# A change to a kernel

A Trainium2 kernel in raw Bass. Each change is traced through the code before it is run; then its result is given, and at the end why.

## The inputs

From the reference program:

~~~python
D_MODEL = 1024
BATCH = 1
SEQ = 512
DEPTH = 1
GRID_W = 64
CTX_LEN = 256
MIX_WIDTH = D_MODEL
POOL_WIDTH = MIX_WIDTH // 2
N_POOL_GROUPS = 4
POOL_GROUP_DIM = POOL_WIDTH // N_POOL_GROUPS
POOL_WINDOWS = (2, 4, 8, 16)
ATTN_WIDTH = MIX_WIDTH - POOL_WIDTH
N_HEADS = 8
HEAD_DIM = ATTN_WIDTH // N_HEADS
NA_KH = 8
NA_KW = 16
NA_QB = 16
NA_KB = 32
NA_NCB = GRID_W // NA_QB
D_FF = 4 * D_MODEL
N_MOD = 6
EPS = 1e-6
N_MEM = 256
MLA_HEADS = 4
QK_NOPE = 128
QK_ROPE = 64
QK_HEAD = QK_NOPE + QK_ROPE
V_HEAD = 128
Q_LORA = 384
KV_LORA = 256
ROPE_THETA = 10000.0
Q_BLOCK = 128
HG_HEADS = 4
HG_DK = 128
HG_DV = 128
HG_CHUNK = 64
MEM_HEADS = 4
MEM_HEAD_DIM = 128
MLA_WIDTH = MLA_HEADS * V_HEAD
HG_KWIDTH = HG_HEADS * HG_DK
HG_WIDTH = HG_HEADS * HG_DV
MEM_WIDTH = MEM_HEADS * MEM_HEAD_DIM
MIX_WIDTH_2 = MLA_WIDTH + HG_WIDTH + MEM_WIDTH
D_FF_2 = -(-8 * D_MODEL // (3 * 256)) * 256
IN_WIDTH = Q_LORA + KV_LORA + QK_ROPE + 2 * HG_KWIDTH + 2 * HG_WIDTH + MEM_WIDTH
def setup_inputs(seed=0):
    out = dict(first_inputs(seed))
    for name, value in second_inputs(seed + 1).items():
        if name != "x":
            out[name + "_2"] = value
    return out
def setup_inputs(seed=0):
    import zlib
    import numpy as np
    out = dict(_drawn_inputs(seed))
    spreads = {}
    factors = {'rpb': 8.0,
     'q_a_norm_2': 3.98,
     'mla_q_norm_2': 4.108,
     'mla_k_norm_2': 4.073,
     'hg_lb_logits_2': 8.0,
     'hg_out_norm_2': 4.307,
     'mem_q_norm_2': 3.57,
     'mla_out_norm_2': 3.622,
     'mem_out_norm_2': 3.83,
     'norm_ffn_2': 2.766}
    for name, (base, spread) in spreads.items():
        noise = np.random.default_rng([zlib.crc32(name.encode()), seed]).standard_normal(out[name].shape)
        drawn = base * np.exp(spread * noise) if base else spread * noise
        out[name] = __import__('jax').numpy.asarray(drawn.astype(out[name].dtype))
    for name, factor in factors.items():
        out[name] = (out[name] * factor).astype(out[name].dtype)
    return out
~~~

## The kernel

This version passes the check below. Parts that the changes do not touch are left out, as marked.

~~~python
import itertools
from collections import namedtuple
import numpy as np
import concourse.bass as bass
from concourse import mybir
F32 = mybir.dt.float32
F32R = mybir.dt.float32r
U8 = mybir.dt.uint8
I32 = mybir.dt.int32
ALU = mybir.AluOpType
ACT = mybir.ActivationFunctionType
AX = mybir.AxisListType.X
EPS = 1e-6
NEG = -1e30
NRAW = 4
NHL = 3
CB = 8
# ... lines 18 to 20 left out
    at = 0
# ... lines 22 to 30 left out
O_ID, O_PERM, O_NA, O_CAUSAL, O_INVF, NCST = 0, 128, 256, 1024, 1152, 1153
WIDE = {"w_in": (12, 16), "w_mem_kv_2": (4, 8), "w_in_2": (14, 18), "w_ukv_2": (4, 8)}
HALF = {"w_mlp_out": 16, "w_down_2": 11, "w_out_2": 4}
def plan_weights():
    plan = []
    def tile(name, m, ks, raw=False):
        plan.extend((name, k, m, raw) for k in ks)
    def wide(name, m0, ks):
        plan.extend((name, k, m0 + j, False) for k in ks for j in range(4))
    def group(tiles, ks):
        plan.extend((name, k, m, False) for k in ks for name, m in tiles)
    late = iter([(sec, k) for sec in range(2, 6) for k in range(8)])
    def mod_rows():
        sec, k = next(late)
        plan.extend(("w_mod", k, 8 * sec + j, True) for j in range(8))
# ... lines 46 to 61 stand in the diff
        tile("w_out", m, range(8))
    group([("w_mem_kv_2", m) for m in range(4)], range(8))
    wide("w_mem_kv_2", 4, range(8))
    for half in range(2):
        if half == 0:
            group([("w_mlp_in", m) for m in range(4)], range(8))
        for m in range(4 if half == 0 else 0, 16):
            tile("w_mlp_in", 16 * half + m, range(8))
        for m in range(8):
            if half == 0:
                mod_rows()
# ... lines 73 to 89 left out
    for half in range(2):
# ... lines 91 to 103 left out
def _wide(name, m):
    lo, hi = WIDE.get(name, (0, 0))
# ... lines 106 to 108 left out
    for at, b in enumerate(PLAN):
# ... lines 110 to 115 left out
    for at, b in enumerate(PLAN):
# ... lines 117 to 124 left out
PLACE, SPLIT, COUNT, RAISED, ROWS = _tables()
SPLIT_AT = list(SPLIT)
def done(name, k, m):
    return COUNT[PLACE[name, k, m]]
# ... lines 129 to 132 left out
def reach(name, k, m, chunks=NHL):
    n, c = number(name, k, m), PLACE[name, k, m] // CB
    return sum(SPLIT_AT[i] < c + NRAW for i in range(min(n + chunks, len(SPLIT))))
class Queue:
    def __init__(self, engine):
        self.engine, self.met = engine, {}
    def wait_ge(self, sem, value):
        if value > self.met.get(sem.name, 0):
            self.engine.wait_ge(sem, value)
            self.met[sem.name] = value
SIGNALS = (
    "raw0 raw1 raw2 raw3 vec_in xq0_in xq1_in ident_in ctx_in cst_in pool_in xn_in bias0_in bias1_in vo_in mem_in "
# ... lines 145 to 151 stand in the diff
    "scores biased top expd recip scaled turned turned_sb weighed attended "
    "mix y y_sq m_sq k_mem v_mem post xt_sum "
    "mk_sq mk_n relu relu_sq y_half y_full lb_v lb_a "
    "post2 add2_v add2_g f_raw sig gate kk q_raw q_silu qk masks angle trig vt_a vt_v "
    "r0_mm r0_cp r0_px r0_v r0_ex r0_a r0_g r1_mm r1_cp r1_px r1_v r1_ex r1_a r1_g "
    "mq mq_sq mq_n gg om_n gg_silu gg_n "
    "lat qp qp_sq qp_g kg k_sq kg_g rope_mm rope qn qn_sq q_n kn kn_sq k_n col col_sb vl_mm vl_a vl_v "
    "mix2_hi mix2 part x2_s x2 ga silu_g gm gu x_out"
).split()
Signals = namedtuple("Signals", SIGNALS)
def before(**stages):
# ... lines 163 to 170 stand in the diff
REST = before(h1=4, hc=4, hm=4, h2=4)
LO = before(b=32, h3=8, lat=5, ml=4, h4=8, fb=22)
ROOTS = ("x ctx mem mix pre_mlp mk0 mk1 mk2 mk3 post_mlp h3 mq0 mq1 mq2 mq3 hg0 hg1 hg2 hg3 lq lk q0 q1 q2 q3 "
         "k0 k1 k2 k3 om ol ffn").split()
# ... lines 175 to 179 left out
def summed(name):
    return SUMMED.index(name) + 1
# ... lines 182 to 199 left out
    of, n = {}, 0
# ... lines 201 to 211 left out
    for half in range(2):
# ... lines 213 to 223 left out
    for half in range(2):
# ... lines 225 to 228 left out
BANK = _banks()
def build(nc, xt, xn, ctxt, memt, pos, wall, vec, cst, invc, hmask, rpbw, poolw, out):
    s = Signals(*[nc.alloc_semaphore(f"s_{n}") for n in SIGNALS])
    raw_in = (s.raw0, s.raw1, s.raw2, s.raw3)
    bias_in = (s.bias0_in, s.bias1_in)
    mask_in = (s.mask0_in, s.mask1_in)
    K = 1024
    base = 16512
    def at(name, offset, shape, dt=F32):
        return nc.alloc_sbuf_tensor_at(name, shape, dt, offset=base + offset)
    xT = at("xT", 0, [128, 8, 512])
    hH = at("hH", 16 * K, [128, 8, 512], F32R)
    hL = at("hL", 32 * K, [128, 8, 512], F32R)
    raw = [at("raw", (48 + 4 * i) * K, [128, CB * 128]) for i in range(NRAW)]
    wH = [at("wH", (64 + 4 * i) * K, [128, CB * 128], F32R) for i in range(NHL)]
    wL = [at("wL", (76 + 4 * i) * K, [128, CB * 128], F32R) for i in range(NHL)]
    tm = [at("tmp", (88 + 2 * i) * K, [128, 512]) for i in range(4)]
    rs = [at("rs", (96 + 2 * i) * K, [128, 512]) for i in range(2)]
    acc = [at("acc", (100 + 2 * i) * K, [128, 512]) for i in range(2)]
# ... lines 248 to 250 left out
    ones = at("ones", t0 + 5312, [128, 128])
    mod = at("mod", t0 + 5824, [128, 48, 2])
    coef = at("coef", t0 + 6208, [128, 5, 8])
# ... lines 254 to 256 left out
    R = t0 + 6656
# ... lines 258 to 261 left out
    hcH = at("hcH", R, [128, 8, 256], F32R)
    hcL = at("hcL", R + 8 * K, [128, 8, 256], F32R)
# ... lines 264 to 266 left out
    kT = at("kT", R + 32 * K, [128, 4, 512])
    kcT = at("kcT", R + 40 * K, [128, 4, 256])
    vO = at("vO", R + 44 * K, [128, 3, 512])
    vC = at("vC", R + 50 * K, [128, 2, 512])
# ... lines 271 to 277 stand in the diff
    bra = [at("bra", Q + 2880 * i, [128, 720]) for i in range(2)]
    bms = [at("bms", Q + 5760 + 3 * K * i, [128, 3, 256]) for i in range(2)]
    P1 = [at("P", Q + 11904 + 2 * K * i, [128, 512]) for i in range(3)]
    PT1 = [at("PTs", Q + 18048 + 2 * K * i, [128, 512]) for i in range(2)]
# ... lines 282 to 325 left out
    bank = [nc.alloc_psum_tensor(f"bank{i}", [128, 512], F32)[:, :] for i in range(8)]
    STAT = bank[7]
# ... lines 328 to 335 left out
    ident = cs[:, O_ID:O_ID + 128]
    perm = cs[:, O_PERM:O_PERM + 128]
    cc = vcs("cc")
# ... lines 339 to 353 left out
    def tensor_program():
        pe = Queue(nc.tensor)
        matmul, transpose = nc.tensor.matmul, nc.tensor.transpose
        freed = [None] * 8
        def claim(b):
            if freed[b]:
                pe.wait_ge(*freed[b])
            return bank[b]
        def weights(name, k, m, width=1):
# ... lines 363 to 365 left out
            lo, hi = p % CB * 128, (p % CB + width) * 128
# ... lines 367 to 371 left out
        def tile(name, m, ks, outs, part=None):
            for n, k in enumerate(ks):
                if part is not None and n not in part:
                    continue
                w_h, w_l, raise_ = weights(name, k, m)
                for o, x in outs:
                    x_h, x_l, sem, value = x(k)
                    pe.wait_ge(sem, value)
                    mm = products(o, w_h, w_l, x_h, x_l, n == 0, n == len(ks) - 1)
                if raise_:
                    mm.then_inc(s.product, 1)
        def group(tiles, ks, x, outs, beside=None):
            for n, k in enumerate(ks):
                x_h, x_l, sem, value = x(k)
                pe.wait_ge(sem, value)
                for (name, m), o in zip(tiles, outs):
                    w_h, w_l, raise_ = weights(name, k, m)
                    mm = products(o, w_h, w_l, x_h, x_l, n == 0, n == len(ks) - 1)
                    if raise_:
                        mm.then_inc(s.product, 1)
                if beside is not None:
                    beside(k)
        def rows(name, m0, ks, tokens, outs, beside=None):
            for n, k in enumerate(ks):
                w_h, w_l, raise_ = weights(name, k, m0, 4)
                for x, o in zip(tokens, outs):
# ... lines 398 to 401 left out
                    mm = matmul(o, x_l, w_h, start=False, stop=n == len(ks) - 1)
                if raise_:
                    mm.then_inc(s.product, 1)
                if beside is not None:
                    beside(k)
        def statistic(name, parts, n=512):
            o = claim(7)
            for i, (sq, lo, hi) in enumerate(parts):
                mm = matmul(o[:, 0:n], ones[lo:hi, :], sq, start=i == 0, stop=i == len(parts) - 1)
            mm.then_inc(s.summed, 1)
            freed[7] = s.root, logged(name)
        def scores(a, i, parts):
            o = claim(a.sc(i))
            for lhsT, rhs, c0, c1, first, last in parts:
                mm = matmul(o[:, c0:c1], lhsT, rhs, start=first, stop=last)
            mm.then_inc(s.scores, 1)
            freed[a.sc(i)] = s.expd, a.base + i + 1
        def turn(a, i):
            o = claim(a.pt(i))
            pe.wait_ge(s.scaled, a.base + i + 1)
            for c in range(0, a.w(i), 128):
                mm = transpose(o[:, c:c + 128], a.P[i % 3][:, c:c + 128], ident)
            mm.then_inc(s.turned, 1)
            freed[a.pt(i)] = s.turned_sb, a.base + i + 1
        def weigh(a, i, o, values):
            pe.wait_ge(s.turned_sb, a.base + i + 1)
            for n, v in enumerate(values):
                mm = matmul(o, v, a.PT[i % 2][:, 128 * n:128 * n + 128], start=n == 0, stop=n == len(values) - 1)
# ... lines 430 to 448 stand in the diff
            o = claim(7)
            pe.wait_ge(s.mod_acc, 8 * (sec - 1))
            for j in range(8):
# ... lines 452 to 486 stand in the diff
            freed[b] = s.k, 2 * (m - 8) + 1
            freed[b2] = s.k, 2 * (m - 8) + 2
            g = m - 8
            o = claim(b3)
            pe.wait_ge(s.pooled, POOL_STEPS[g])
            pe.wait_ge(s.pool_in, 32)
# ... lines 493 to 499 stand in the diff
                    for i in range(n)]
        outs = [claim(i) for i in range(6)]
        rows("w_in", 12, range(8), tokens(hH, hL, X1, 4) + tokens(hcH, hcL, XC, 2), outs, first_values)
# ... lines 503 to 526 left out
        for i in range(near.n + 3):
            if i < near.n:
                near_scores(i)
            if 0 <= i - 2 < near.n:
# ... lines 531 to 537 stand in the diff
        group([("w_out", m) for m in range(4)], range(8), MX, [claim(BANK["w_out", m]) for m in range(4)])
        for m in range(4):
            freed[BANK["w_out", m]] = s.y_sq, m + 1
        for m in range(4, 8):
            tile("w_out", m, range(8), [(claim(BANK["w_out", m]), MX)])
            freed[BANK["w_out", m]] = s.y_sq, m + 1
            if m == 5:
                pe.wait_ge(s.add_v, ADD_V.m + 7)
                statistic("mem", [(acc[1][:, 0:256], 0, 128)], 256)
        def XM(k):
            return hmH[:, k, :], hmL[:, k, :], s.rest_g if k % 2 else s.rest_v, REST.hm + k // 2 + 1
        def mixer_statistic(k):
            if k == 1:
                pe.wait_ge(s.add_g, ADD_G.y + 7)
# ... lines 552 to 556 left out
        outs = [claim(BANK["mem_v", i]) for i in range(2)]
        sums = claim(7)
        def residual_sums(k):
            pe.wait_ge(s.sq, SQ.xt + k + 1)
            matmul(sums, ones[:, :], tm[2 + k % 2][:, :], start=k == 0, stop=k == 7).then_inc(s.xt_sum, 1)
        rows("w_mem_kv_2", 4, range(8), tokens(hmH, hmL, XM, 2), outs, residual_sums)
        freed[7] = s.root, logged("pre_mlp")
# ... lines 564 to 567 left out
        for half in range(2):
# ... lines 569 to 593 left out
        group(fs, range(8), X3, [claim(BANK[t]) for t in fs])
# ... lines 595 to 609 left out
        def recurrence(which):
            ee, aa, px = EE[which], AA[which], PX[which]
            for n, h in enumerate((which, which + 2)):
                mm0, cp0, g0, v0, a0 = 11 * n, 8 * n, 10 * n, 5 * n, 3 * n
                def level(j, lhs, rhs):
                    b = next(ring)
                    o = claim(b)
                    for c in range(4):
                        d = slice(128 * c, 128 * c + 128)
                        mm = matmul(o[:, d], lhs[:, d], rhs[:, d], start=True, stop=True)
# ... lines 620 to 637 left out
                for c in range(3):
                    mm = transpose(o[:, 128 * c:128 * c + 128], ek[:, 128 * c:128 * c + 128], ident)
# ... lines 640 to 647 left out
                for c in range(3):
                    d = slice(128 * c, 128 * c + 128)
                    mm = matmul(o[:, d], ek[:, d], vt[:, c, 128 * h:128 * h + 128], start=True, stop=True)
# ... lines 651 to 657 left out
                for c in range(4):
                    d = slice(128 * c, 128 * c + 128)
                    mm = matmul(o[:, d], vt[:, c, 128 * h:128 * h + 128], aa[:, d], start=True, stop=c == 0)
                    if c:
                        mm = matmul(o[:, d], px[:, 0, 128 * (c - 1):128 * c], eq[:, d], start=False, stop=True)
# ... lines 663 to 690 left out
        def value_rows(n):
            outs = [claim(BANK["vl", 2 * n + i]) for i in range(2)]
            for k in range(2):
# ... lines 694 to 696 left out
                for i, o in enumerate(outs):
                    t = slice(256 * n + 128 * i, 256 * n + 128 * i + 128)
                    mm = products(o, x_h[:, t], x_l[:, t], w_h, w_l, k == 0, k == 1)
# ... lines 700 to 710 left out
        def dense(d):
# ... lines 712 to 729 left out
            elif d < 30:
                j = d - 28
                if j == 0:
                    o = claim(7)
                    pe.wait_ge(s.root, rooted("lk"))
                    for i in range(4):
                        mm = matmul(o[:, i:i + 1], rs[0][0:1, 128 * i:128 * i + 128], ones[0:1, 0:1], start=True,
# ... lines 737 to 824 left out
        for half in range(2):
# ... lines 826 to 845 left out
    def scalar_program():
# ... lines 847 to 849 left out
        held = [None] * 4
        def ahead(name, k, m, chunks=NHL):
            nonlocal split_n
            while split_n < reach(name, k, m, chunks):
                i = split_n
                c = SPLIT_AT[i]
                n = sum(b is not None for b in PLAN[c * CB:c * CB + CB]) * 128
                act.wait_ge(raw_in[c % NRAW], 16 * (c // NRAW + 1))
                if i >= NHL:
                    act.wait_ge(s.product, chunk_done(i - NHL))
                activation(wH[i % NHL][:, 0:n], raw[c % NRAW][:, 0:n], ACT.Copy).then_inc(s.w_hi, 1)
                split_n += 1
        def room(t):
            if held[t]:
                act.wait_ge(*held[t])
        def copy(dst, src, sem, scale=None):
            if scale is None:
                activation(dst, src, ACT.Copy).then_inc(sem, 1)
            else:
                activation(dst, src, ACT.Copy, scale=scale).then_inc(sem, 1)
        def root(name, features, dst, n=512, from_=None):
            if from_ is None:
                act.wait_ge(s.summed, summed(name))
            else:
                act.wait_ge(*from_)
            activation(dst[:, 0:n], STAT[:, 0:n], ACT.Ln, bias=eps[:, 0:1], scale=1.0 / features).then_inc(s.root, 1)
            act.wait_ge(s.root, logged(name))
            activation(dst[:, 0:n], dst[:, 0:n], ACT.Exp, scale=-0.5).then_inc(s.root, 1)
        def square(dst, src, sem):
            activation(dst, src, ACT.Square).then_inc(sem, 1)
        def exponent(a, i):
# ... lines 881 to 883 left out
            activation(a.P[i % 3][:, 0:w], bank[a.sc(i)][:, 0:w], ACT.Exp, bias=small[i % 6][:, 0:1], scale=a.scale,
# ... lines 885 to 888 left out
            act.wait_ge(s.weighed, max(a.base, g - 1))
            copy(a.PT[i % 2][:, 0:w], bank[a.pt(i)][:, 0:w], s.turned_sb)
        nc.scalar.dma_start(vecs[:, :], vec).then_inc(s.vec_in, 16)
# ... lines 892 to 947 stand in the diff
                g = m - 8
                act.wait_ge(s.pool_mm, g + 1)
                copy(up[:, g, 0:512], bank[BANK["pool", g]], s.pool_y, vc("pool_scale", g))
        for k in range(8):
            ahead("w_in", k, 12)
        act.wait_ge(s.product, done("w_in", 7, 15))
# ... lines 954 to 956 left out
        def near_out(i):
# ... lines 958 to 962 left out
            activation(tm[0][:, :].rearrange("p (r c) -> p c r", c=64),
                       bank[near.o(i)].rearrange("p (c r) -> p c r", r=8), ACT.Copy).then_inc(s.attended, 1)
            act.wait_ge(s.attended, n + 1)
            copy(hH[:, 4 + n, :], tm[0][:, :], s.hi)
        act.wait_ge(s.rest_g, REST.hc + 4)
# ... lines 968 to 1033 left out
        for j in range(8):
            act.wait_ge(s.mult, MULT.h2 + j + 1)
            activation(hH[:, j, :], tm[j % 2][:, :], ACT.Identity, bias=mod[:, 24 + j, 0:1],
                       scale=coef[:, 3, j:j + 1]).then_inc(s.hi, 1)
# ... lines 1038 to 1053 left out
        for half in range(2):
# ... lines 1055 to 1354 left out
        for half in range(2):
# ... lines 1356 to 1369 left out
    def vector_program():
        dve = Queue(nc.vector)
        tt, ts, stt = nc.vector.tensor_tensor, nc.vector.tensor_scalar, nc.vector.scalar_tensor_tensor
        late_n = 0
        def rest(low, src, high, sem):
            tt(low, src, high.bitcast(F32), ALU.subtract).then_inc(sem, 1)
        def late_rows(n):
            nonlocal late_n
            for _ in range(n):
                k, c = late_n % 8, ROWS[16 + late_n]
                dve.wait_ge(raw_in[c % NRAW], 16 * (c // NRAW + 1))
                dve.wait_ge(s.silu_c, 1)
                ck = cc[:, 2 * k:2 * k + 1]
                if k == 0:
                    dve.wait_ge(s.mod_sum, late_n // 8)
                    ts(macc[:, :], raw[c % NRAW][:, :], ck, None, ALU.mult).then_inc(s.mod_acc, 1)
                else:
                    dve.wait_ge(s.mod_acc, late_n)
                    stt(out=macc[:, :], in0=raw[c % NRAW][:, :], scalar=ck, in1=macc[:, :], op0=ALU.mult,
                        op1=ALU.add).then_inc(s.mod_acc, 1)
                late_n += 1
        def late_vector(sec):
            dve.wait_ge(s.mod_sum, sec - 1)
            tt(mod[:, 8 * sec:8 * sec + 8, 0], STAT[:, 0:8], vcs("b_mod")[:, 8 * sec:8 * sec + 8],
               ALU.add).then_inc(s.mod_late, 1)
        def top(a, i):
            g, w = a.base + i, a.w(i)
            b, sm = bank[a.sc(i)], small[i % 6]
            nc.vector.tensor_reduce(sm[:, 0:1], b[:, 0:w], AX, ALU.max, negate=True).then_inc(
                s.biased if a.scale != 1.0 else s.top, 1)
        def normalize(a, i):
            g, w, sm = a.base + i, a.w(i), small[i % 6]
            dve.wait_ge(s.expd, g + 1)
            nc.vector.reciprocal(sm[:, 2:3], sm[:, 1:2]).then_inc(s.recip, 1)
            dve.wait_ge(s.recip, g + 1)
# ... lines 1405 to 1416 stand in the diff
            for sec in range(2):
                tt(mod[:, 8 * sec + f0:8 * sec + f0 + 4, :],
                   STAT[:, 8 * sec:8 * sec + 8].rearrange("p (j c) -> p j c", c=2),
                   view(vcs("b_mod"), 8 * sec + f0, [[1, 4], [0, 2]]), ALU.add).then_inc(s.mod_ab, 1)
            dve.wait_ge(s.mod_ab, 2 * half + 2)
            for c in range(2):
                stt(out=coef[:, c, f0:f0 + 4], in0=mod[:, 8 + f0:12 + f0, c], scalar=1.0,
                    in1=vcs("g_pre_mix")[:, f0:f0 + 4], op0=ALU.add, op1=ALU.mult).then_inc(s.coef_a, 1)
        def first_norm(half):
            dve.wait_ge(s.coef_a, 2 * half + 2)
            for j in range(4 * half, 4 * half + 4):
                dve.wait_ge(s.x_scaled, j + 1)
                if j >= 2:
                    dve.wait_ge(s.rest_g if j % 2 else s.rest_v, REST.h1 + j // 2)
                t = tm[j % 2][:, :]
                ts(t, xq[:, j, :], coef[:, 0, j:j + 1], mod[:, j, 0:1], ALU.mult, ALU.add).then_inc(s.full, 1)
                if j % 2 == 0:
                    dve.wait_ge(s.hi, HI.h1 + j + 1)
                    dve.wait_ge(s.full, FULL.h1 + j + 1)
                    rest(hL[:, j, :], t, hH[:, j, :], s.rest_v)
        first_vectors(0)
        first_coefficients(0)
# ... lines 1439 to 1445 stand in the diff
        for j in range(1, 8):
            dve.wait_ge(s.sq, SQ.c + j + 1)
            if j > 1:
                dve.wait_ge(s.add_v, ADD_V.c + j - 1)
            tt(acc[1][:, 0:256], acc[1][:, 0:256], tm[2 + j % 2][:, 0:256], ALU.add).then_inc(s.add_v, 1)
        def window(g):
            w = (2, 4, 8, 16)[g]
            n = POOL_STEPS[g - 1] if g else 0
            src, length, step, i = up[:, g, :], 528, 1, 0
            dve.wait_ge(s.u, g + 1)
            dve.wait_ge(s.pad, 2)
            while step < w:
                o = pa[i % 2][:, 0:length - step]
                dve.wait_ge(s.pooled, n)
                tt(o, src[:, 0:length - step], src[:, step:length], ALU.add).then_inc(s.pooled, 1)
                src, length, step, i, n = pa[i % 2], length - step, 2 * step, i + 1, n + 1
            lo = w // 2
            dve.wait_ge(s.pooled, n)
            dve.wait_ge(s.pool_in, 32)
            tt(icn[:, g, :], src[:, 8 - lo:520 - lo], icn[:, g, :], ALU.mult).then_inc(s.pooled, 1)
            dve.wait_ge(s.pooled, n + 1)
            tt(icn[:, g, :], icn[:, g, :], up[:, g, 8:520], ALU.subtract).then_inc(s.pooled, 1)
        def context_norm(j0):
            def scale(j):
                dve.wait_ge(s.root, rooted("ctx"))
                if j >= 2:
                    dve.wait_ge(s.rest_g if j % 2 else s.rest_v, REST.hc + j // 2)
                tt(tm[j % 2][:, 0:256], xc[:, j, :], rs[1][:, 0:256], ALU.mult).then_inc(s.mult, 1)
            def shift(j):
                t = tm[j % 2][:, 0:256]
                dve.wait_ge(s.hi, HI.hc + j + 1)
                dve.wait_ge(s.mult, MULT.hc + j + 1)
                ts(t, t, coef[:, 1, j:j + 1], mod[:, j, 1:2], ALU.mult, ALU.add).then_inc(s.full, 1)
                if j % 2 == 0:
                    dve.wait_ge(s.full, FULL.hc + j + 1)
                    rest(hcL[:, j, :], t, hcH[:, j, :], s.rest_v)
            scale(j0)
            scale(j0 + 1)
# ... lines 1484 to 1500 stand in the diff
        nc.vector.tensor_copy(vC[:, 0, :], bank[4]).then_inc(s.v_v, 1)
        for i in range(near.n + 3):
            if i < near.n:
# ... lines 1504 to 1506 left out
                dve.wait_ge(s.bias, 3 * h + 3)
                tt(o, o, bms[h % 2][:, (0, 1, 1, 2)[nb], :], ALU.add).then_inc(s.biased, 1)
                dve.wait_ge(s.biased, i + 1)
# ... lines 1510 to 1518 stand in the diff
        stt(out=coef[:, 3, :], in0=mod[:, 32:40, 0], scalar=1.0, in1=vcs("g_pre_mlp"), op0=ALU.add,
            op1=ALU.mult).then_inc(s.coef_b, 1)
        for j in range(1, 8):
            dve.wait_ge(s.m_sq, j + 1)
            if j > 1:
                dve.wait_ge(s.add_v, ADD_V.m + j - 1)
            tt(acc[1][:, 0:256], acc[1][:, 0:256], tm[2 + j % 2][:, 0:256], ALU.add).then_inc(s.add_v, 1)
        dve.wait_ge(s.root, rooted("mem"))
        dve.wait_ge(s.mix, 8)
        for j in range(9):
            if j < 8:
                if j >= 2:
                    dve.wait_ge(s.rest_g if j % 2 else s.rest_v, REST.hm + j // 2)
                stt(out=tm[j % 2][:, 0:256], in0=xm[:, j, :], scalar=vc("norm_mem_2", j), in1=rs[0][:, 0:256],
                    op0=ALU.mult, op1=ALU.mult).then_inc(s.full, 1)
            if j and j % 2:
                dve.wait_ge(s.hi, HI.hm + j)
                dve.wait_ge(s.full, FULL.hm + j)
                rest(hmL[:, j - 1, :], tm[0][:, 0:256], hmH[:, j - 1, :], s.rest_v)
        dve.wait_ge(s.root, rooted("mix"))
        dve.wait_ge(s.coef_b, 2)
        dve.wait_ge(s.xn_in, 16)
        for j in range(8):
# ... lines 1542 to 1545 left out
            tt(xT[:, j, :], xT[:, j, :], y[:, j, :], ALU.add).then_inc(s.post, 1)
        dve.wait_ge(s.root, rooted("pre_mlp"))
        dve.wait_ge(s.rest_g, REST.hm + 4)
        for j in range(9):
            if j < 8:
                if j >= 2:
                    dve.wait_ge(s.rest_g if j % 2 else s.rest_v, REST.h2 + j // 2)
# ... lines 1553 to 1590 left out
        for half in range(2):
# ... lines 1592 to 1882 left out
        for half in range(2):
            for m in range(11 * half, 11 * half + 11):
                t = tm[m % 4][:, :]
                dve.wait_ge(s.product, done("w_gate_2", 7, m))
                if m >= 4:
                    dve.wait_ge(s.hi, HI.fb + m - 3)
                elif m >= 2:
                    dve.wait_ge(s.add_g, ADD_G.x2 + 10)
                tt(t, bank[BANK["w_gate_2", m]], rsx[:, :], ALU.mult).then_inc(s.ga, 1)
                dve.wait_ge(s.gm, m + 1)
                dve.wait_ge(s.product, done("w_up_2", 7, m))
                tt(t, t, bank[BANK["w_up_2", m]], ALU.mult).then_inc(s.gu, 1)
                dve.wait_ge(s.hi, HI.fb + m + 1)
                dve.wait_ge(s.gu, m + 1)
                rest(bl[m % 11], t, bh[m % 11], s.lo)
            for m in range(8):
                dve.wait_ge(s.product, done("w_down_2", 11 * half + 10, m))
                tt(xT[:, m, :], xT[:, m, :], bank[BANK["w_down_2", 8 * half + m]], ALU.add).then_inc(s.x_out, 1)
    def gpsimd_program():
        pool = Queue(nc.gpsimd)
        tt = nc.gpsimd.tensor_tensor
        split_n = 0
        def ahead(name, k, m, chunks=NHL):
            nonlocal split_n
            while split_n < reach(name, k, m, chunks):
                i = split_n
                c = SPLIT_AT[i]
                n = sum(b is not None for b in PLAN[c * CB:c * CB + CB]) * 128
                pool.wait_ge(s.w_hi, i + 1)
                tt(wL[i % NHL][:, 0:n], raw[c % NRAW][:, 0:n], wH[i % NHL][:, 0:n].bitcast(F32),
                   ALU.subtract).then_inc(s.w_lo, 1)
                split_n += 1
        def rest(low, src, high, sem):
            tt(low, src, high.bitcast(F32), ALU.subtract).then_inc(sem, 1)
# ... lines 1917 to 1947 stand in the diff
            pool.wait_ge(s.cst_in, 16)
            if h >= 2:
                pool.wait_ge(s.biased, 4 * (h - 1))
            for n, j0 in enumerate((16, 8, 0)):
                src = bra[h % 2][:, :].rearrange("p (j f) -> p j f", f=15)[:, 16 - j0:48 - j0, 0:8][:, ::-1, ::-1]
                tt(bms[h % 2][:, n, :].rearrange("p (j f) -> p j f", f=8), src,
                   cs[:, O_NA + 256 * n:O_NA + 256 * n + 256].rearrange("p (j f) -> p j f", f=8),
                   ALU.add).then_inc(s.bias, 1)
        pool.wait_ge(s.pool_mm, 4)
        bias(0)
        for k in range(8):
            ahead("w_in", k, 12)
        for i in range(near.n + 3):
            if i % 8 == 2 and i > 2:
                n = i // 8 - 1
                pool.wait_ge(s.hi, HI.mix + MIXED[4 + n])
# ... lines 1964 to 1968 left out
            if i % 4 == 1 and i < 16:
                g = i // 4
                pool.wait_ge(s.hi, HI.mix + MIXED[g])
# ... lines 1972 to 1975 left out
        for m in range(1, 8):
            ahead("w_out", 7, m)
            if m == 5:
                for j in (1, 3, 5, 7):
                    pool.wait_ge(s.hi, HI.hm + j + 1)
# ... lines 1981 to 1992 left out
        for half in range(2):
# ... lines 1994 to 2113 left out
        for m in range(8):
            ahead("w_out_2", 3, m)
            if m:
                if m > 1:
                    pool.wait_ge(s.add_g, ADD_G.x2 + 3 + m - 1)
# ... lines 2119 to 2122 left out
        for half in range(2):
# ... lines 2124 to 2134 left out
    def sync_program():
        sp = Queue(nc.sync)
        mod_n = 0
        def bias_load(h):
            if h >= 2:
# ... lines 2140 to 2153 stand in the diff
                    for h in range(2):
                        nc.sync.dma_start(vO[64 * h:64 * h + 64, i, :],
# ... lines 2156 to 2167 stand in the diff
                    nc.sync.dma_start(tm[i][:, :], hmask[:, 4 * i:4 * i + 4, :].rearrange("p l t -> p (l t)")
                                      ).then_inc(mask_in[i], 16)
            if c >= NRAW:
                f = c - NRAW
                if f in SPLIT:
                    sp.wait_ge(s.w_lo, SPLIT[f] + 1)
                elif ROWS.index(f) < 16:
                    sp.wait_ge(s.mod_mm, ROWS.index(f) + 1)
                else:
                    sp.wait_ge(s.mod_acc, ROWS.index(f) - 15)
            nc.sync.dma_start(raw[c % NRAW][:, :], wall[c]).then_inc(raw_in[c % NRAW], 16)
# ... lines 2179 to 2220 left out
def _arrays(i):
# ... lines 2222 to 2234 left out
    for n, blk in enumerate(PLAN):
        if blk is not None:
            name, k, m, _ = blk
# ... lines 2238 to 2274 left out
~~~

## The check

Each version is built for the chip and then run in the instruction-level simulator with its race detector on. The run must end, and the outputs must be finite and agree with the reference within bounds. A version can fail by a data race, a semaphore race, a deadlock, NaN or inf, wrong values, a read of memory that it has not written, or a refusal by the build. The simulator fills memory that was never written with NaN and refuses most reads of bytes that still belong to an earlier tile. The race detector takes semaphore waits and drains, with what follows from them, as order. Queue order serves between TensorE's matmuls and transposes, except in the row-tile case below; on another engine it does not order a compute instruction's write after an earlier compute instruction's read, whatever the distance. It also counts as data races, when nothing orders them, two engines on one PSUM bank and 32-partition quadrant, reads included; two matmuls from different row tiles of one tiling mode into one bank and quadrant; and two Pool instructions in which different Q7 cores both read or both write the same 16 partitions, the cores being counted from each operand's start partition. A wait on an engine's compute instruction covers its earlier compute instructions. Most reads of SBUF or PSUM bytes last written under another tensor's name are refused, padding included.

## Change 1, to the kernel above

~~~diff
--- before.py
+++ after.py
@@ -46,16 +46,14 @@
     for half in range(2):
         for k in range(8):
             plan.extend(("w_mod", k, 8 * sec + 4 * half + j, True) for sec in range(2) for j in range(4))
-    group([("w_in", m) for m in range(4)], range(8))
-    for m in range(4, 12):
-        for _ in range(1 if m < 8 else 2):
+        group([("w_in", m) for m in range(6)], range(4 * half, 4 * half + 4))
+    for m in range(6, 12):
+        tile("w_in", m, range(8))
+        for _ in range((0, 0, 2, 4, 4, 6)[m - 6]):
             mod_rows()
-        tile("w_in", m, range(8))
     for k in range(0, 8, 2):
         wide("w_in", 12, range(k, k + 2))
         mod_rows()
-        mod_rows()
-    for _ in range(4):
         mod_rows()
     group([("w_out", m) for m in range(4)], range(8))
     for m in range(4, 8):
@@ -145,7 +143,7 @@
     "pos_in mask0_in mask1_in out_done "
     "w_hi w_lo product "
     "summed root "
-    "ones silu_c mod_mm mod_row mod_col mod_ab coef_a mod_acc mod_sum mod_late coef_b coef_c "
+    "ones sel silu_c mod_mm mod_row mod_col mod_ab coef_a mod_acc mod_sum mod_late coef_b coef_c "
     "sq add_v add_g hi mult full rest_v rest_g lo "
     "x_scaled "
     "u pad q k v_a v_v pooled pool_mm pool_y bias "
@@ -163,8 +161,8 @@
     n = [0, *itertools.accumulate(stages.values())]
     return namedtuple("Before", stages)(*n[:-1])
 SQ = before(x=8, c=8, xt=8, f=8, h3=8, lat=5, om=4, x2=12)
-ADD_V = before(c=7, m=7, h3=7)
-ADD_G = before(x=7, y=7, f=7, lat=3, om=3, x2=10)
+ADD_V = before(x=3, c=7, m=7, h3=7)
+ADD_G = before(x=3, y=7, f=7, lat=3, om=3, x2=10)
 HI = before(h1=8, hc=8, mix=8, hm=8, h2=8, b=32, h3=8, lat=5, ml=4, h4=8, fb=22)
 MULT = before(hc=8, h2=8)
 FULL = before(h1=8, hc=8, hm=8, h2=8)
@@ -271,7 +269,9 @@
     up = at("up", R + 54 * K, [128, 4, 528])
     Q = R + 54 * K + 8448
     xq = at("xq", Q, [128, 8, 512])
-    mrow = [at("mrow", Q + (16 + 4 * i) * K, [2, 1024]) for i in range(2)]
+    mrow = [at("mrow", Q + (16 + 2 * i) * K, [128, 512]) for i in range(2)]
+    cond = at("cond", Q + 20 * K, [128, 8, 32])
+    sel = at("sel", Q + 21 * K, [128, 2])
     pa = [at("pa", Q + 2112 * i, [128, 528]) for i in range(2)]
     icn = at("icn", Q + 4224, [128, 4, 512])
     pw = at("pw", Q + 4224 + 8 * K, [128, 4, 128])
@@ -430,19 +430,24 @@
             mm.then_inc(s.weighed, 1)
         def first_rows(n):
             half, k = divmod(n, 8)
-            pe.wait_ge(raw_in[n % NRAW], 16 * (n // NRAW + 1))
-            pe.wait_ge(s.silu_c, 1)
+            c = ROWS[n]
+            pe.wait_ge(raw_in[c % NRAW], 16 * (c // NRAW + 1))
+            pe.wait_ge(s.silu_c, 2)
+            pe.wait_ge(s.mod_row, half)
             for i in range(2):
-                mm = matmul(bank[2 * half + i][0:2, :], cc[:, 2 * k:2 * k + 2], raw[n % NRAW][:, 512 * i:512 * i + 512],
-                            start=k == 0, stop=k == 7)
+                g = 32 * (2 * i + k % 2)
+                mm = matmul(bank[6][g:g + 32, :], cond[:, k, :], raw[c % NRAW][:, 512 * i:512 * i + 512], start=k < 2,
+                            stop=k >= 6)
             mm.then_inc(s.mod_mm, 1)
         def first_columns(half):
             o = claim(7)
-            pe.wait_ge(s.ident_in, 16)
-            pe.wait_ge(s.mod_row, 2 * half + 2)
-            for j in range(8):
-                mm = matmul(o[:, 2 * j:2 * j + 2], mrow[half][:, 128 * j:128 * j + 128], ident[0:2, 0:2],
-                            start=True, stop=True)
+            pe.wait_ge(s.sel, 3)
+            pe.wait_ge(s.mod_row, half + 1)
+            for i in range(2):
+                g = slice(64 * i, 64 * i + 64)
+                for j in range(4):
+                    mm = matmul(o[:, 8 * i + 2 * j:8 * i + 2 * j + 2], mrow[half][g, 128 * j:128 * j + 128], sel[g, :],
+                                start=True, stop=True)
             mm.then_inc(s.mod_col, 1)
             freed[7] = s.mod_ab, 2 * half + 2
         def late_columns(sec):
@@ -452,35 +457,39 @@
                 mm = matmul(o[:, j:j + 1], macc[:, 128 * j:128 * j + 128], ones[:, 0:1], start=True, stop=True)
             mm.then_inc(s.mod_sum, 1)
             freed[7] = s.mod_late, sec - 1
-        pe.wait_ge(s.ones, 2)
-        for n in range(10):
+        pe.wait_ge(s.ones, 3)
+        for n in range(6):
             first_rows(n)
-        freed[0:2] = [(s.mod_row, 1), (s.mod_row, 2)]
+        pe.wait_ge(s.add_g, ADD_G.x + 3)
+        pe.wait_ge(s.add_v, ADD_V.x + 3)
+        statistic("x", [(acc[0][:, :], 0, 128), (acc[1][:, :], 0, 128)])
+        first_rows(6)
+        first_rows(7)
         first_columns(0)
-        pe.wait_ge(s.add_g, ADD_G.x + 7)
-        statistic("x", [(acc[0][:, :], 0, 128)])
-        for n in range(10, 16):
-            first_rows(n)
-        freed[2:4] = [(s.mod_row, 3), (s.mod_row, 4)]
+        freed[6] = s.mod_row, 2
         def X1(k):
             return hH[:, k, :], hL[:, k, :], s.rest_g if k % 2 else s.rest_v, REST.h1 + k // 2 + 1
         def XC(k):
             return hcH[:, k, :], hcL[:, k, :], s.rest_g if k % 2 else s.rest_v, REST.hc + k // 2 + 1
-        def second_columns(k):
-            if k == 1:
+        def second_half(k):
+            if k < 2:
+                for n in range(8 + 4 * k, 12 + 4 * k):
+                    first_rows(n)
+            if k == 2:
                 first_columns(1)
-        us = [("w_in", m) for m in range(4)]
-        outs = [claim(BANK[t]) for t in us]
-        group(us, range(8), X1, outs, second_columns)
+            if k == 5:
+                pe.wait_ge(s.add_v, ADD_V.c + 7)
+                statistic("ctx", [(acc[1][:, 0:256], 0, 128)], 256)
+        first = [("w_in", m) for m in range(6)]
+        group(first, range(8), X1, [claim(BANK[t]) for t in first], second_half)
         for m in range(4):
             freed[BANK["w_in", m]] = s.u, m + 1
-        pe.wait_ge(s.add_v, ADD_V.c + 7)
-        statistic("ctx", [(acc[1][:, 0:256], 0, 128)], 256)
         for m in range(4, 8):
-            tile("w_in", m, range(8), [(claim(BANK["w_in", m]), X1)])
+            if m >= 6:
+                tile("w_in", m, range(8), [(claim(BANK["w_in", m]), X1)])
             freed[BANK["w_in", m]] = s.q, m - 3
         for m in range(8, 12):
-            if m == 9:
+            if m == 11:
                 late_columns(2)
             b, b2, b3 = BANK["w_in", m], BANK["ctx", m], BANK["pool", m - 8]
             tile("w_in", m, range(8), [(claim(b), X1), (claim(b2)[:, 0:256], XC)])
@@ -493,7 +502,7 @@
             matmul(o, pw[:, g, :], icn[:, g, :], start=True, stop=True).then_inc(s.pool_mm, 1)
             freed[b3] = s.pool_y, g + 1
         def first_values(k):
-            if k == 3:
+            if k == 1:
                 late_columns(3)
         def tokens(h_h, h_l, x, n):
             return [lambda k, i=i: (h_h[:, k, 128 * i:128 * i + 128], h_l[:, k, 128 * i:128 * i + 128], *x(k)[2:])
@@ -531,7 +540,7 @@
                 turn(near, i - 2)
             if 0 <= i - 3 < near.n:
                 near_values(i - 3)
-            if i == 28:
+            if i == 4:
                 late_columns(4)
         def MX(k):
             return hH[:, k, :], hL[:, k, :], s.mix, MIXED[k]
@@ -892,56 +901,69 @@
         nc.scalar.dma_start(xq[:, 0:4, :], xt[:, 0:4, :]).then_inc(s.xq0_in, 16)
         nc.scalar.dma_start(xq[:, 4:8, :], xt[:, 4:8, :]).then_inc(s.xq1_in, 16)
         nc.scalar.dma_start(cs[:, 0:O_NA], cst[:, 0:O_NA]).then_inc(s.ident_in, 16)
-        act.wait_ge(s.ones, 2)
+        act.wait_ge(s.ones, 3)
         act.wait_ge(s.vec_in, 16)
+        activation(cond[:, :, 0:2], cc.rearrange("p (k c) -> p k c", c=2), ACT.Silu).then_inc(s.silu_c, 1)
         activation(cc, cc, ACT.Silu).then_inc(s.silu_c, 1)
         nc.scalar.preload_act_table_set("natural_log_exp_and_others")
         for j in range(8):
             act.wait_ge(s.xq1_in if j >= 4 else s.xq0_in, 16)
-            if j == 0:
-                square(acc[0][:, :], xq[:, 0, :], s.sq)
+            if j < 2:
+                square(acc[j][:, :], xq[:, j, :], s.sq)
             else:
                 t = 2 + j % 2
                 room(t)
                 square(tm[t][:, :], xq[:, j, :], s.sq)
-                held[t] = s.add_g, ADD_G.x + j
+                held[t] = (s.add_v, ADD_V.x + j // 2) if j % 2 else (s.add_g, ADD_G.x + j // 2)
         root("x", 1024, rs[0])
-        def first_norm(half):
-            act.wait_ge(s.coef_a, 2 * half + 2)
-            for j in range(4 * half, 4 * half + 4):
-                act.wait_ge(s.x_scaled, j + 1)
-                activation(hH[:, j, :], xq[:, j, :], ACT.Identity, bias=mod[:, j, 0:1],
-                           scale=coef[:, 0, j:j + 1]).then_inc(s.hi, 1)
+        def first_norm(j):
+            act.wait_ge(s.coef_a, 2 * (j // 4) + 2)
+            act.wait_ge(s.x_scaled, j + 1)
+            activation(hH[:, j, :], xq[:, j, :], ACT.Identity, bias=mod[:, j, 0:1],
+                       scale=coef[:, 0, j:j + 1]).then_inc(s.hi, 1)
+        ahead("w_in", 0, 0, 1)
         first_norm(0)
-        ahead("w_in", 0, 0)
+        first_norm(1)
+        ahead("w_in", 0, 0, 2)
+        first_norm(2)
+        first_norm(3)
         nc.scalar.dma_start(xc, ctxt).then_inc(s.ctx_in, 16)
         nc.scalar.dma_start(cs[:, O_NA:], cst[:, O_NA:]).then_inc(s.cst_in, 16)
-        first_norm(1)
-        ahead("w_in", 7, 3)
+        ahead("w_in", 0, 0, 3)
         for j in range(8):
             act.wait_ge(s.ctx_in, 16)
             if j == 0:
+                act.wait_ge(s.summed, summed("x"))
                 square(acc[1][:, 0:256], xc[:, 0, :], s.sq)
             else:
                 t = 2 + j % 2
                 room(t)
                 square(tm[t][:, 0:256], xc[:, j, :], s.sq)
                 held[t] = s.add_v, ADD_V.c + j
+            if j == 3:
+                ahead("w_in", 4, 0, 1)
+        first_norm(4)
+        first_norm(5)
+        ahead("w_in", 4, 0, 2)
+        first_norm(6)
+        first_norm(7)
+        ahead("w_in", 4, 0, 3)
         root("ctx", 1024, rs[1], 256)
+        for j in range(8):
+            act.wait_ge(s.mult, MULT.hc + j + 1)
+            activation(hcH[:, j, :], tm[j % 2][:, 0:256], ACT.Identity, bias=mod[:, j, 1:2],
+                       scale=coef[:, 1, j:j + 1]).then_inc(s.hi, 1)
+        ahead("w_in", 7, 6, 2)
         act.wait_ge(s.pad, 2)
-        for m in range(4):
+        for m in range(12):
+            if m >= 6:
+                ahead("w_in", 7, m)
             act.wait_ge(s.product, done("w_in", 7, m))
-            activation(up[:, m, 8:520].rearrange("p (r c) -> p c r", c=64),
-                       bank[BANK["w_in", m]].rearrange("p (c r) -> p c r", r=8), ACT.Copy).then_inc(s.u, 1)
-        for m in range(4, 12):
-            ahead("w_in", 7, m)
-            act.wait_ge(s.product, done("w_in", 7, m))
-            if m < 8:
+            if m < 4:
+                activation(up[:, m, 8:520].rearrange("p (r c) -> p c r", c=64),
+                           bank[BANK["w_in", m]].rearrange("p (c r) -> p c r", r=8), ACT.Copy).then_inc(s.u, 1)
+            elif m < 8:
                 copy(qT[:, m - 4, :], bank[BANK["w_in", m]], s.q, 0.125)
-                for j in (2 * m - 8, 2 * m - 7):
-                    act.wait_ge(s.mult, MULT.hc + j + 1)
-                    activation(hcH[:, j, :], tm[j % 2][:, 0:256], ACT.Identity, bias=mod[:, j, 1:2],
-                               scale=coef[:, 1, j:j + 1]).then_inc(s.hi, 1)
             else:
                 copy(kT[:, m - 8, :], bank[BANK["w_in", m]], s.k)
                 copy(kcT[:, m - 8, :], bank[BANK["ctx", m]][:, 0:256], s.k)
@@ -1405,12 +1427,20 @@
             ts(a.P[i % 3][:, 0:w], a.P[i % 3][:, 0:w], sm[:, 2:3], None, ALU.mult).then_inc(s.scaled, 1)
         nc.vector.memset(ones[:, :], 1.0).then_inc(s.ones, 1)
         nc.vector.memset(eps[:, :], EPS).then_inc(s.ones, 1)
+        nc.vector.memset(cond[:, :, :], 0.0).then_inc(s.ones, 1)
+        for j in (3, 5, 7):
+            dve.wait_ge(s.sq, SQ.x + j + 1)
+            dve.wait_ge(s.add_v, ADD_V.x + j // 2 - 1)
+            tt(acc[1][:, :], acc[1][:, :], tm[3][:, :], ALU.add).then_inc(s.add_v, 1)
+        dve.wait_ge(s.ident_in, 16)
+        tt(sel[:, :], ident[:, 0:2], ident[:, 32:34], ALU.add).then_inc(s.sel, 1)
+        for n, g in enumerate((64, 96)):
+            dve.wait_ge(s.sel, n + 1)
+            tt(sel[:, :], sel[:, :], ident[:, g:g + 2], ALU.add).then_inc(s.sel, 1)
         dve.wait_ge(s.vec_in, 16)
         def first_vectors(half):
             dve.wait_ge(s.mod_mm, 8 * half + 8)
-            for i in range(2):
-                nc.vector.tensor_copy(mrow[half][:, 512 * i:512 * i + 512],
-                                      bank[2 * half + i][0:2, :]).then_inc(s.mod_row, 1)
+            nc.vector.tensor_copy(mrow[half][:, :], bank[6]).then_inc(s.mod_row, 1)
         def first_coefficients(half):
             f0 = 4 * half
             dve.wait_ge(s.mod_col, half + 1)
@@ -1439,7 +1469,8 @@
         dve.wait_ge(s.root, rooted("x"))
         for j in range(8):
             tt(xq[:, j, :], xq[:, j, :], rs[0][:, :], ALU.mult).then_inc(s.x_scaled, 1)
-        first_norm(0)
+            if j == 3:
+                first_norm(0)
         first_vectors(1)
         first_coefficients(1)
         first_norm(1)
@@ -1484,17 +1515,19 @@
             shift(j0)
             shift(j0 + 1)
         dve.wait_ge(s.rest_g, REST.h1 + 4)
-        for m in range(4, 12):
-            late_rows(1 if m < 8 else 2)
-            if m < 8:
-                window(m - 4)
-                context_norm(2 * m - 8)
-            if m == 9:
-                late_vector(2)
-        for k in range(1, 8, 2):
-            late_rows(2)
-            if k == 3:
-                late_vector(3)
+        for j in range(0, 8, 2):
+            context_norm(j)
+        window(0)
+        window(1)
+        late_rows(2)
+        window(2)
+        late_rows(4)
+        window(3)
+        late_rows(2)
+        late_vector(2)
+        late_rows(8)
+        late_vector(3)
+        late_rows(8)
         dve.wait_ge(s.product, done("w_in", 7, 15))
         nc.vector.tensor_copy(vE[:, 0, :], bank[0]).then_inc(s.v_v, 1)
         nc.vector.tensor_copy(vE[:, 2, :], bank[2]).then_inc(s.v_v, 1)
@@ -1510,9 +1543,7 @@
                 top(near, i)
             if 0 <= i - 1 < near.n:
                 normalize(near, i - 1)
-            if i % 8 == 3 and i < 32:
-                late_rows(1)
-            if i == 28:
+            if i == 5:
                 late_vector(4)
         dve.wait_ge(s.mod_late, 3)
         tt(coef[:, 2, :], mod[:, 16:24, 0], vcs("g_post_mix"), ALU.mult).then_inc(s.coef_b, 1)
@@ -1917,31 +1948,36 @@
         def add_squares(sums, j, there, first):
             pool.wait_ge(there, first + j + 1)
             tt(sums, sums, tm[2 + j % 2][:, :], ALU.add).then_inc(s.add_g, 1)
-        for j in range(1, 8):
-            if j > 1:
-                pool.wait_ge(s.add_g, ADD_G.x + j - 1)
+        for j in (2, 4, 6):
+            if j > 2:
+                pool.wait_ge(s.add_g, ADD_G.x + j // 2 - 1)
             add_squares(acc[0][:, :], j, s.sq, SQ.x)
-        def first_norm(half):
-            for j in range(4 * half + 1, 4 * half + 4, 2):
-                pool.wait_ge(s.full, FULL.h1 + j + 1)
-                pool.wait_ge(s.hi, HI.h1 + j + 1)
-                rest(hL[:, j, :], tm[1][:, :], hH[:, j, :], s.rest_g)
-        first_norm(0)
-        ahead("w_in", 0, 0)
+        def first_norm(j):
+            pool.wait_ge(s.full, FULL.h1 + j + 1)
+            pool.wait_ge(s.hi, HI.h1 + j + 1)
+            rest(hL[:, j, :], tm[1][:, :], hH[:, j, :], s.rest_g)
+        ahead("w_in", 0, 0, 1)
         first_norm(1)
+        ahead("w_in", 0, 0, 2)
+        first_norm(3)
+        ahead("w_in", 0, 0, 3)
+        ahead("w_in", 4, 0, 1)
+        first_norm(5)
+        ahead("w_in", 4, 0, 2)
+        first_norm(7)
+        ahead("w_in", 4, 0, 3)
         pool.wait_ge(s.hi, HI.h1 + 8)
         pool.wait_ge(s.full, FULL.h1 + 8)
         nc.gpsimd.dma_start(pw[:, :, :], poolw).then_inc(s.pool_in, 16)
         nc.gpsimd.dma_start(icn[:, :, :], invc.partition_broadcast(128)).then_inc(s.pool_in, 16)
         nc.gpsimd.memset(up[:, :, 0:8], 0.0).then_inc(s.pad, 1)
         nc.gpsimd.memset(up[:, :, 520:528], 0.0).then_inc(s.pad, 1)
-        ahead("w_in", 7, 3)
-        for m in range(4, 12):
+        for j in (1, 3, 5, 7):
+            pool.wait_ge(s.full, FULL.hc + j + 1)
+            rest(hcL[:, j, :], tm[1][:, 0:256], hcH[:, j, :], s.rest_g)
+        ahead("w_in", 7, 6, 2)
+        for m in range(6, 12):
             ahead("w_in", 7, m)
-            if m < 8:
-                j = 2 * m - 7
-                pool.wait_ge(s.full, FULL.hc + j + 1)
-                rest(hcL[:, j, :], tm[1][:, 0:256], hcH[:, j, :], s.rest_g)
         nc.gpsimd.dma_start(xT[:, :, :], xn).then_inc(s.xn_in, 16)
         def bias(h):
             pool.wait_ge(bias_in[h % 2], 16 * (h // 2 + 1))
@@ -2140,14 +2176,14 @@
                 sp.wait_ge(s.bias, 3 * (h - 1))
             nc.sync.dma_start(bra[h % 2][:, :], rpbw[h]).then_inc(bias_in[h % 2], 16)
         first_v = PLACE["w_in", 0, 12] // CB
-        late_mod = ROWS[16 + 20:16 + 24]
+        first_out = PLACE["w_out", 0, 0] // CB
         h_f = PLACE["w_in_2", 0, 10] // CB
         for c in range(NCHUNK):
             if c == first_v + NRAW:
                 sp.wait_ge(s.pool_mm, 4)
                 bias_load(0)
                 bias_load(1)
-            if c == late_mod[0] + NRAW:
+            if c == first_out:
                 sp.wait_ge(s.v_a, 2)
                 sp.wait_ge(s.v_v, 2)
                 for i in range(3):
@@ -2156,12 +2192,9 @@
                                           vE[64 - 64 * h:128 - 64 * h, i + h, :]).then_inc(s.vo_in, 16)
                 bias_load(2)
                 bias_load(3)
-            if c == late_mod[1] + NRAW:
-                bias_load(4)
-                bias_load(5)
-            if c == late_mod[2] + NRAW:
-                bias_load(6)
-                bias_load(7)
+            if c == first_out + NRAW:
+                for h in range(4, 8):
+                    bias_load(h)
             if c == h_f + NRAW:
                 sp.wait_ge(s.lo, LO.b + 32)
                 for i in range(2):
~~~

### Trace

1. Hunks in order.
 - Plan: mod rows are split into halves around a 6-tile `w_in` group, k 0-3 then 4-7. Late rows are redistributed.
 - Signals: `sel` is added. `ADD_V` gets x=3 and `ADD_G` x=3.
 - Buffers: `mrow` becomes two [128,512] tiles; `cond` and `sel` are new, at Q+20K and Q+21K.
 - PE: `first_rows` writes bank 6 in four 32-partition strips. `first_columns` reads 64-partition halves of `mrow` and writes bank 7. Second-half work moves inside the group.
 - PE: late columns are moved (m==11, k==1, i==4).
 - ACT: first norm is per j, ctx squares sit between j=3 and j=4, and the hcH work moves.
 - DVE: `cond` memset, half of the x squares, `sel`, one `mrow` copy, `first_norm(0)` inside the scaling loop, late rows rearranged.
 - Pool: three x adds, first norm per j.
 - SP: `vO` and bias loads are rekeyed to `first_out`.

2. Late-row plan count. The m loop gives 0+0+2+4+4+6 = 16, and the four value pairs give one row group each after their `wide`. The old trailing calls are gone, and the pair loop gives 2 per step, 8 in all. The sum is 24, and DVE takes 2+4+2+8+8 = 24. The count agrees.

3. New buffers. `mrow` takes Q+16K to Q+20K, `cond` is 8·32·4 = 1024 bytes to Q+21K, and `sel` is 8 bytes. All lie inside the old mrow extent, which ended at Q+24K. `cond` is zeroed by DVE (third `ones`). ACT waits `s.ones, 3` before writing columns 0:2, and PE waits `silu_c` 2 (the second activation covers the first). No unwritten byte is read.

4. Values of the row products. For k=0, g is 0 and 64; for k=1, 32 and 96; start is `k < 2`. The zero region is bank × written quadrant, as the Trainium skill's PSUM page states, so each strip starts once. k=6 and 7 end them. All use 128 rows, so only column tiles differ. Bank 6 is then wholly written, 128×512, and the DVE copy to `mrow` is fully defined.

5. `sel` is ident[:,0:2] plus columns 32:34, 64:66 and 96:98. Row p has a one at column p%32 when p%32 is 0 or 1. Summing rows 0-63 therefore adds strips 0 and 32, even and odd k. The arithmetic is right, and `sel` 3 is awaited.

6. Does `first_columns` keep the row-tile rule? For i=0, `mrow[half][0:64, ...]` and `sel[0:64]` give row tile 0 with K=64. For i=1, `[64:128]` gives the row tile at 64. Each has M=128, so each output covers all four quadrants. Both go to `o = claim(7)`: columns 0:8 for i=0, 8:16 for i=1. Between the last i=0 matmul (columns 6:8) and the first i=1 matmul (columns 8:10) there is no wait; `claim` and both `wait_ge` calls precede the loop.

7. Disjoint columns do not help. The check names two matmuls from different row tiles of one tiling mode into one bank and quadrant, and queue order does not serve across row tiles. The Trainium skill's PSUM page says the same: such writes collide, giving silently wrong sums at one or two columns. The old code used K=2 at rows 0:2 for all eight, one row tile. This is a data race, met at `first_columns(0)`.

8. Weight-ring progress in the first group: chunks 0-7 are rows, 8-10 weights, 11-18 rows, 19-21 weights. After k=0 PE wants chunks 11-14; chunk 14 needs chunk 10 split, which `ahead("w_in", 0, 0, 3)` gives. Splits 0-2 wait on no product. Chunk 19's load needs `mod_mm` 13, raised in k=1. No cycle there.

9. The ctx squares on ACT now stand before `first_norm(4)`. At j=1, t=3 and `held[3]` becomes `(s.add_v, ADD_V.c + 1)` = 4. At j=3 `room(3)` waits for `add_v` 4. Who raises it? Only three x adds come earlier, giving 3. The fourth is the DVE ctx loop, placed after `first_norm(1)`.

10. DVE `first_norm(1)` at j=4 waits `s.hi` for HI.h1+5 = 5. ACT has raised four by then, j=0..3; the fifth is `first_norm(4)`, after the ctx loop. ACT waits on DVE and DVE on ACT. In the old order ACT's second half preceded the ctx squares. This is a deadlock on every schedule.

11. Remaining places. Chunk `first_out` loads `vO` after `v_a` and `v_v`; the plan places no late rows after it, so the order is consistent. `late_columns` at m=11 needs 8 `mod_acc`, matched by 2+4+2 rows. BANK for `w_in` 4 and 5 is on left-out lines.

12. Two faults stand. The row-tile pair in bank 7 is issued for half 0, before coefficients and hence before ACT reaches the ctx squares, and its unordered state depends on no schedule. The deadlock comes later, at ctx square j=3. The race detector should meet the bank-7 pair first; if it did not count it, the run would stop in the cycle. The forecast is a data race, with deadlock as the alternative.

Verdict before the run: it fails with a data race (chance of passing: 3 in 100).

### Result

The version failed with a data race.

~~~text
PsumBankConflict: PSUM bank conflict (core 0): PE WRITE(bank7) and the earlier PE WRITE(bank7) both use PSUM bank 7, partitions 0-31, and nothing orders them: the earlier instruction is PE instruction #22 and engine PE is only synchronized with PE instructions through #18. PSUM collision: two Tensor Engine matmuls from different row tiles (stationary operands at SBUF partitions 0 and 64, tiling mode 64x128) write the same PSUM bank quadrant (partitions 0-127 and 0-127) without ordering. The PE array runs different row tiles of one tiling mode concurrently; on trn2 this is NRT error 1004 (PSUM_COLLISION) at 4 or more fp32 columns per matmul and silently wrong sums at 1-2 columns.
Prior Instruction I-759 :  PE Matmult out=[dt.float32@bank7_set+6:[[512, 128], [1, 2]]] in=[dt.float32@sel_101_set:[[2, 64], [1, 2]], dt.float32@mrow_98_set+384:[[512, 64], [1, 128]]] start_tensor_calc=True stop_tensor_calc=True tile_size=(64, 128) tile_position=(0, 0) 
Current Instruction I-760 :  PE Matmult out=[dt.float32@bank7_set+8:[[512, 128], [1, 2]]] in=[dt.float32@sel_101_set+128:[[2, 64], [1, 2]], dt.float32@mrow_98_set+32768:[[512, 64], [1, 128]]] start_tensor_calc=True stop_tensor_calc=True tile_size=(64, 128) tile_position=(64, 0) 
  Fil
~~~

## Trying a fix

Steps 6 and 7 found it: I-759 and I-760, at tile positions (0, 0) and (64, 0), write columns 6:8 and 8:10 of bank 7. Four `sel` columns keep K at 128. Step 10's cycle needs the ctx adds ahead of `first_vectors(1)`; the in-place Silu needs a wait.

~~~diff
--- before.py
+++ after.py
@@ -272,5 +272,5 @@
     mrow = [at("mrow", Q + (16 + 2 * i) * K, [128, 512]) for i in range(2)]
     cond = at("cond", Q + 20 * K, [128, 8, 32])
-    sel = at("sel", Q + 21 * K, [128, 2])
+    sel = at("sel", Q + 21 * K, [128, 4])
     pa = [at("pa", Q + 2112 * i, [128, 528]) for i in range(2)]
     icn = at("icn", Q + 4224, [128, 4, 512])
@@ -442,11 +442,10 @@
         def first_columns(half):
             o = claim(7)
-            pe.wait_ge(s.sel, 3)
+            pe.wait_ge(s.sel, 2)
             pe.wait_ge(s.mod_row, half + 1)
             for i in range(2):
-                g = slice(64 * i, 64 * i + 64)
                 for j in range(4):
-                    mm = matmul(o[:, 8 * i + 2 * j:8 * i + 2 * j + 2], mrow[half][g, 128 * j:128 * j + 128], sel[g, :],
-                                start=True, stop=True)
+                    mm = matmul(o[:, 8 * i + 2 * j:8 * i + 2 * j + 2], mrow[half][:, 128 * j:128 * j + 128],
+                                sel[:, 2 * i:2 * i + 2], start=True, stop=True)
             mm.then_inc(s.mod_col, 1)
             freed[7] = s.mod_ab, 2 * half + 2
@@ -905,4 +904,5 @@
         act.wait_ge(s.vec_in, 16)
         activation(cond[:, :, 0:2], cc.rearrange("p (k c) -> p k c", c=2), ACT.Silu).then_inc(s.silu_c, 1)
+        act.wait_ge(s.silu_c, 1)
         activation(cc, cc, ACT.Silu).then_inc(s.silu_c, 1)
         nc.scalar.preload_act_table_set("natural_log_exp_and_others")
@@ -1434,8 +1434,6 @@
             tt(acc[1][:, :], acc[1][:, :], tm[3][:, :], ALU.add).then_inc(s.add_v, 1)
         dve.wait_ge(s.ident_in, 16)
-        tt(sel[:, :], ident[:, 0:2], ident[:, 32:34], ALU.add).then_inc(s.sel, 1)
-        for n, g in enumerate((64, 96)):
-            dve.wait_ge(s.sel, n + 1)
-            tt(sel[:, :], sel[:, :], ident[:, g:g + 2], ALU.add).then_inc(s.sel, 1)
+        for g in (0, 64):
+            tt(sel[:, g // 32:g // 32 + 2], ident[:, g:g + 2], ident[:, g + 32:g + 34], ALU.add).then_inc(s.sel, 1)
         dve.wait_ge(s.vec_in, 16)
         def first_vectors(half):
@@ -1472,7 +1470,4 @@
             if j == 3:
                 first_norm(0)
-        first_vectors(1)
-        first_coefficients(1)
-        first_norm(1)
         for j in range(1, 8):
             dve.wait_ge(s.sq, SQ.c + j + 1)
@@ -1480,4 +1475,7 @@
                 dve.wait_ge(s.add_v, ADD_V.c + j - 1)
             tt(acc[1][:, 0:256], acc[1][:, 0:256], tm[2 + j % 2][:, 0:256], ALU.add).then_inc(s.add_v, 1)
+        first_vectors(1)
+        first_coefficients(1)
+        first_norm(1)
         def window(g):
             w = (2, 4, 8, 16)[g]
~~~

All eight column matmuls use one full row tile, and the `sel` column pairs are zero on the other half's rows. `sel` grows to 16 bytes inside the old `mrow` room. The ctx adds now need only ACT squares, and `ahead` at j=3 needs rows that PE reaches without the second norm. The main remaining risk is the left-out `BANK` table: bank 6 must stay out of the six-tile group. Chance of passing: 71 in 100.

The patched version deadlocked.

~~~text
DeadlockException: Deadlock detected!
simulate(): machine quiescent with 57 timeline(s) still parked — deadlock:
  core 0 I-11447: parked on SemWait { wait: SyncWait { sync_type: semaphore, id: 120, ant_name: Some("s_w_hi"), wait_mode: sem_ge_imm, wait_value: Some(17), wait_reg: None }, receive_overhead_ns: 35 }
  core 0 I-11449: parked on DeviceAcquire { device: Engine { engine: Pool, component: WAIT_STAGE }, role: OTHER, parts: DeviceParts { mask: 65535, mode: 0 } }
  core 0 I-11450: parked on DeviceAcquire { device: Engine { engine: Pool, component: WAIT_STAGE }, role: OTHER, parts: DeviceParts { mask: 65535, mode: 0 } }
  core 0 I-11451: parked on DeviceAcquire { device: Engine { engine: Pool, component: WAIT_STAGE }, role: OTHER, parts: DeviceParts { mask: 65535, mode: 0 } }
[cut]
~~~

### A second try, on top of the first

The bank 7 report and step 10's cycle are gone; another deadlock that they hid now shows. Splits 0 to 15 are chunks 8-10, 19-24, 27, 32, 37, 44, 47, 50 and 53, so the Pool wait for `s_w_hi` 17 is for split 16, chunk 56, which is `first_out`. ACT raises it in `ahead("w_in", k, 12)` at k=6, in chunk 53, since 56 is below 53 + `NRAW`. ACT's `v_a` copies follow that loop. But SP holds chunk 56 until `v_a` 2, because the change put the `vO` block at `c == first_out`. The message is cut, so SP's and ACT's own parked waits are not seen. A repair can let chunk 56 load before those waits; one chunk later is the nearest place, and `vO` and the bias rows still come before any load that waits for a `w_out` split.

~~~diff
--- before.py
+++ after.py
@@ -2182,5 +2182,5 @@
                 bias_load(0)
                 bias_load(1)
-            if c == first_out:
+            if c == first_out + 1:
                 sp.wait_ge(s.v_a, 2)
                 sp.wait_ge(s.v_v, 2)
~~~

Chunk 56 now needs only the release of chunk 52, `mod_acc` 22, which DVE raises before its value copies. ACT can split it, leave the loop and raise `v_a`; SP then sends `vO` before chunk 57. Chunks 57 to 59 replace chunks 53 to 55, all released before attention, so the block for biases 4 to 7 is still reached. A later fault in left-out lines could still show. Chance of passing: 80 in 100.

The patched version passed the check.

The pass confirms that neither deadlock remains and that bank 7 is clean in the simulator; the patched version was not run on a chip. It cures. It orders some work later than the change did: DVE finishes the context adds before `first_vectors(1)`, and SP sends `vO` and biases 2 and 3 one chunk later. The first try says that step 10's cycle "needs the ctx adds ahead of `first_vectors(1)`"; by the printed order, moving the second norms ahead of the context squares on ACT would also break it. The Silu wait was tested by no run alone. The left-out `BANK` lines were flagged as a risk, not read.

## Why change 1 failed

Row tiles decide the first fault: two matmuls from different row tiles of one tiling mode may not write one bank and quadrant without a wait or an explicit drain between them, whatever their columns. The check's text and the Trainium skill's PSUM page give this rule. Before the change, `ident[0:2, 0:2]` kept all eight in one row tile.

Two waiting cycles stood behind it. The rule: a wait placed before work that its own producer needs never ends. One is the trace's, over the context squares. In the other, `ahead` reaches splits fewer than `NRAW` chunks past its tile. The old plan had six row chunks between the last value chunk and the first `w_out` chunk, seven apart, so SP could hold the latter for `v_a`. The change leaves two, three apart, and `ahead` asks for the held chunk before the `v_a` copies.

A chip would be harmed: that page gives silently wrong sums at 1-2 columns, and these matmuls have 2. Not run there.

The trace in hindsight. The forecast was right. Steps 6 and 7 decided it, down to the pair of matmuls.

Step 2, "the four value pairs give one row group each": two each, 8 in all, as the same step then counts. Step 11, "the plan places no late rows after it": 24 of the 32 late row groups come before `first_out`; the other 8 follow, from `if half == 0: mod_rows()` in the `w_mlp_in` section. Its "so the order is consistent" is false too: SP held `first_out` for `v_a`, while ACT wanted that chunk before it raised `v_a`. So step 12's "Two faults stand" misses a third. It also misses the Silu pair: the second writes `cc` in place after the first has read it, and nothing between them waits; by the check's rule for engines other than TensorE, queue order does not order that. No run reported it.

The deadlock of steps 9 and 10 follows from the printed code: `add_v` stops at 3 while ACT wants 4, and `s.hi` stops at 4 while DVE wants 5. No run showed it alone. The patched version lacks it, since the context adds now precede `first_vectors(1)` on DVE.

To carry over. When a change splits a matmul's contraction rows into pieces starting at different partitions, check whether the pieces write the same PSUM bank and quadrants without a wait or an explicit drain between them; disjoint columns and TensorE queue order do not separate row tiles of one tiling mode. When it also reorders a load plan, recheck how far each prefetch reaches against every load that is held for a later step of the same engine.
